# A change to a kernel

A Trainium2 kernel in raw Bass. Each change is traced through the code before it is run; then its result is given, and at the end why.

## The inputs

From the reference program:

~~~python
D_MODEL = 1024
BATCH = 1
SEQ = 512
DEPTH = 2
HEAD_DIM = 64
N_EVEN = (DEPTH + 1) // 2
N_ODD = DEPTH // 2
A_HEADS = D_MODEL // (4 * HEAD_DIM)
B_HEADS = D_MODEL // (2 * HEAD_DIM)
IDX_HEADS = 8
IDX_DIM = 64
TOPK_MAX = 256
C_HEADS = D_MODEL // HEAD_DIM
C_KV_HEADS = C_HEADS // 4
WINDOW = 128
FFN_HIDDEN = ((8 * D_MODEL // 3 + 255) // 256) * 256
Q_BLOCK = 128
NORM_EPS = 1e-6
EVEN_SIZES = (A_HEADS * 2 * HEAD_DIM,
              A_HEADS * 2 * HEAD_DIM,
              A_HEADS * 2 * HEAD_DIM,
              B_HEADS * HEAD_DIM,
              HEAD_DIM,
              HEAD_DIM,
              IDX_HEADS * IDX_DIM,
              IDX_DIM,
              IDX_HEADS)
EVEN_COLS = sum(EVEN_SIZES)
ODD_SIZES = (C_HEADS * HEAD_DIM, C_KV_HEADS * HEAD_DIM, C_KV_HEADS * HEAD_DIM)
ODD_COLS = sum(ODD_SIZES)
N_MIXERS = 2
N_A_LAYERS = (DEPTH + N_MIXERS - 1) // N_MIXERS
N_B_LAYERS = DEPTH // N_MIXERS
SSM_EXPAND = 2
D_INNER = SSM_EXPAND * D_MODEL
def setup_inputs(seed=0):
    out = dict(first_inputs(seed))
    for name, value in second_inputs(seed + 1).items():
        if name != "x":
            out[name + "_2"] = value
    return out
def setup_inputs(seed=0):
    import zlib
    import numpy as np
    out = dict(_drawn_inputs(seed))
    spreads = {}
    factors = {'norm_mix': 2.715,
     'norm_ffn': 4.725,
     'qn_a': 8.0,
     'kn_a': 8.0,
     'lam_q1': 5.867,
     'lam_k1': 8.0,
     'lam_q2': 5.776,
     'lam_k2': 8.0,
     'subln_a': 8.0,
     'qn_b': 8.0,
     'kn_b': 8.0,
     'qn_c': 8.0,
     'kn_c': 8.0,
     'sinks_c': 45.48,
     'cv_norm_2': 68.178,
     'cv_b_pw1_2': 162.968,
     'cv_dw_b_2': 200.0,
     'cv_ln_b_2': 114.229,
     'cv_b_pw2_2': 83.731,
     'ssm_norm_2': 5.618,
     'ssm_conv_b_2': 8.0,
     'ssm_d_2': 57.224,
     'ssm_gate_norm_2': 8.0,
     'cv_ln_g_2': 48.234,
     'ffn_norm_2': 6.909}
    for name, (base, spread) in spreads.items():
        noise = np.random.default_rng([zlib.crc32(name.encode()), seed]).standard_normal(out[name].shape)
        drawn = base * np.exp(spread * noise) if base else spread * noise
        out[name] = __import__('jax').numpy.asarray(drawn.astype(out[name].dtype))
    for name, factor in factors.items():
        out[name] = (out[name] * factor).astype(out[name].dtype)
    return out
~~~

## The kernel

This version passes the check below. Parts that the changes do not touch are left out, as marked.

~~~python
import math
from contextlib import ExitStack
import concourse.bass as bass
from concourse import mybir
ALU = mybir.AluOpType
ACT = mybir.ActivationFunctionType
AX_X = mybir.AxisListType.X
F32 = mybir.dt.float32
F32R = mybir.dt.float32r
P = 128
S = 512
NT = S // P
D = 1024
DC = D // P
HD = 64
F = 2816
FC = F // P
SLOT_W = 256
SLOT_K = 8
A_HEADS, B_HEADS, I_HEADS, C_HEADS, KV_HEADS = 4, 8, 8, 16, 4
TOPK = 128
DI = 2048
# ... lines 23 to 33 left out
AQ, AK, AV, BQ, BK, BV, IQ, IK, IW = 0, 512, 1024, 1536, 2048, 2112, 2176, 2688, 2752
# ... lines 35 to 41 left out
    at, out = 0, {}
# ... lines 43 to 49 left out
def stack_rows():
    at = 0
    for name, n in [("ada_b", 96), ("norm_mix", 16), ("c", 8), ("qk_gain", 6)]:
# ... lines 53 to 55 left out
    at = 128
# ... lines 57 to 63 left out
    at = 256
# ... lines 65 to 68 left out
    ROWS["dw_w"] = 384
stack_rows()
# ... lines 71 to 89 stand in the diff
    order = [("n0", 0, 1), ("even", 13, 13), ("n1", 0, 1), ("n2", 0, 1), ("n3", 0, 1),
             ("n4", 0, 1), ("n5", 0, 1), ("n6", 0, 1), ("ln", 8, 1), ("n7", 0, 1)]
    if sublayers < 8:
        order = order[:order.index((f"n{sublayers}", 0, 1))]
    z = r = 0
    squares, roots = {}, {}
    for name, n, m in order + [("n8", 0, 1)]:
# ... lines 97 to 100 left out
def build(nc, t, out, sublayers=8):
    with ExitStack() as ctx:
# ... lines 103 to 105 left out
        def place(name, shape, dt=F32, offset=None):
            nbytes = 4
            for n in shape[1:]:
                nbytes *= n
            if offset is None:
                offset = base[0]
                base[0] += (nbytes + 31) // 32 * 32
            return nc.alloc_sbuf_tensor_at(name, shape, dt, offset=offset)
# ... lines 114 to 123 left out
        ident = place("ident", [P, P])
# ... lines 125 to 128 left out
        after = place("after", [P, P])
# ... lines 130 to 134 left out
        mod = place("mod", [P, 96])
        cond = place("cond", [P, DC])
# ... lines 137 to 159 left out
        def in_big(name, shape, kb, dt=F32):
            nbytes = 4
            for n in shape[1:]:
                nbytes *= n
            assert kb * KB + nbytes <= big_size, name
            return place(name, shape, dt, offset=big + int(kb * KB))
        x_tok = in_big("x_tok", [P, NT, D], 0)
        rows = in_big("rows", [P, NSTACK, P], 16)
        lam_row = in_big("lam_row", [1, 4, HD], 20)
        lam_prod = in_big("lam_prod", [1, 2, HD], 21)
# ... lines 170 to 177 stand in the diff
        iq = in_big("iq", [P, 4, S], 24)
        bk = in_big("bk", [P, S], 32)
# ... lines 180 to 185 left out
        neg = [in_big(f"neg{j}", [P, 2, S], (68, 84)[j]) for j in range(2)]
        prob = [in_big(f"prob{j}", [P, 2, S], 72 + 4 * j) for j in range(3)]
# ... lines 188 to 194 stand in the diff
        eps_col = {1e-6: place("eps6", [P, 1]), 1e-5: place("eps5", [P, 1])}
        subln_col = place("subln_col", [P, 1])
# ... lines 197 to 232 left out
        bank = [ctx.enter_context(nc.psum_tensor(f"bank{j}", [P, S], F32)) for j in range(8)]
# ... lines 234 to 241 left out
        ada_full = {kb: sem(f"ada_full{kb}") for kb in ADA_EARLY}
        ada_used = sem("ada_used")
        ada_copied = sem("ada_copied")
        ada_col = sem("ada_col")
        ada_added = sem("ada_added")
# ... lines 247 to 289 left out
        idx_summed = sem("idx_summed")
# ... lines 291 to 410 left out
        def dense(d):
            g, r = divmod(d // 2, 5)
# ... lines 413 to 422 left out
        SQ_BASE, ROOT_BASE = square_counts(n_sub)
        block = ctx.enter_context(nc.Block())
        ORDER = ["even", "out0", "gu0", "down0", "odd", "out1", "gu1", "down1", "ssm", "ssm_out", "gu2", "down2",
# ... lines 426 to 433 left out
        def col_range(name, j, n):
# ... lines 435 to 444 stand in the diff
        LATE = {5: 0, 7: 1}
# ... lines 446 to 449 left out
        def ssm_loads(sp, load_slot):
# ... lines 451 to 453 left out
            for g in range(MG):
                at = n + 1 + 5 * g
                for j in range(2):
                    c0 = DI + S * g + SLOT_W * j
                    load_slot(at + j, [(0, w[:, c0:c0 + SLOT_W])])
                c0 = 2 * DI + P * g
                load_slot(at + 2, [(0, w[:, c0:c0 + P]), (P, w[:, c0 + S:c0 + S + P])])
                for j in range(2):
                    c0 = S * g + SLOT_W * j
                    load_slot(at + 3 + j, [(0, w[:, c0:c0 + SLOT_W])])
# ... lines 464 to 466 left out
        def _(sp):
            def row128(ap):
                return ap.rearrange("(r p) -> r p", p=P)
            def load_rows(stack, row, src, signal=params_later):
                n = src.shape[0]
                sp.dma_start(rows[row:row + n, stack, 0:src.shape[1]], src).then_inc(signal, 16)
            load_rows(0, ROWS["c"], row128(t["c"][0]), params_in)
            sp.dma_start(x_tok[:], t["x"][0].rearrange("(t p) d -> p t d", p=P)).then_inc(params_in, 16)
            load_rows(0, ROWS["ada_b"], t["ada_b"].rearrange("l (r p) -> (l r) p", p=P), params_in)
            load_rows(0, ROWS["norm_mix"], t["norm_mix"].rearrange("l (r p) -> (l r) p", p=P), params_in)
            for j, name in enumerate(["qn_a", "kn_a", "qn_b", "kn_b", "qn_c", "kn_c"]):
                r = ROWS["qk_gain"] + j
                sp.dma_start(rows[r:r + 1, 0, :].rearrange("o (a d) -> o a d", a=2),
                             t[name].unsqueeze(1).to_broadcast([1, 2, HD])).then_inc(params_in, 16)
            def later_loads():
                load_rows(1, ROWS["norm_ffn"] - 128, t["norm_ffn"].rearrange("l (r p) -> (l r) p", p=P))
                load_rows(1, ROWS["ffn_norm"] - 128, t["ffn_norm_2"].rearrange("l (r p) -> (l r) p", p=P))
                for name, src in [("cv_norm", "cv_norm_2"), ("cv_b_pw1", "cv_b_pw1_2"), ("cv_dw_b", "cv_dw_b_2"),
                                  ("cv_ln_g", "cv_ln_g_2"), ("cv_ln_b", "cv_ln_b_2"), ("cv_b_pw2", "cv_b_pw2_2"),
                                  ("ssm_norm", "ssm_norm_2"), ("ssm_conv_b", "ssm_conv_b_2")]:
                    load_rows(1, ROWS[name] - 128, row128(t[src][0]))
# ... lines 488 to 495 left out
            def bcast_loads():
                sp.wait_ge(ada_used, 1)
                for j, name in enumerate(["lam_q1", "lam_k1", "lam_q2", "lam_k2"]):
                    sp.dma_start(lam_row[0:1, j, :], t[name]).then_inc(bcast_in, 16)
                for dst, name in [(sink_row, "sinks_c"), (dtb_row, "ssm_dt_bias_2"), (alog_row, "ssm_a_log_2"),
                                  (dskip_row, "ssm_d_2")]:
                    sp.dma_start(dst[:], t[name].partition_broadcast(P)
                                 if len(t[name].shape) == 1 else t[name][0].partition_broadcast(P)).then_inc(bcast_in, 16)
            def load_slot(n, parts):
                if n >= 2:
                    sp.wait_ge(w_split, 2 * (n - 1))
# ... lines 507 to 522 stand in the diff
                def gate_up(i):
                    for j, w in enumerate((wg, wu)):
                        sp.wait_ge(w_split, i * 4 + 2 * (n0 + j - 1))
                        sp.dma_start(w_raw[(n0 + j) % 2][:], w.rearrange("(k p) m -> p k m", p=P)[
                            :, :, bass.ds(i * SLOT_W, SLOT_W)]).then_inc(w_full[(n0 + j) % 2], 16)
                with sp.Fori(0, FC // 2) as i:
                    gate_up(i)
                n0 = SLOT[f"down{f}"]
                with sp.Fori(0, 2) as i:
                    for j in range(6):
                        g, k0 = divmod(j, 3)
                        nk = 8 if k0 < 2 else FC - 16
                        sp.wait_ge(w_split, i * 12 + 2 * (n0 + j - 1))
                        sp.dma_start(w_raw[(n0 + j) % 2][:, 0:nk, :],
                                     wd.rearrange("(k p) m -> p k m", p=P)[
                                         :, 8 * k0:8 * k0 + nk, bass.ds(i * 2 * SLOT_W + g * SLOT_W, SLOT_W)]
                                     ).then_inc(w_full[(n0 + j) % 2], 16)
            we = t["w_in_even"][0]
            even = [[(0, we[:, BK:BK + HD]), (64, we[:, BK:BK + HD]), (128, we[:, IK:IK + HD]), (192, we[:, IK:IK + HD])],
# ... lines 542 to 562 stand in the diff
                load_swiglu(0)
            if n_sub > 2:
# ... lines 565 to 575 left out
            if n_sub > 4:
                ssm_loads(sp, load_slot)
            if n_sub > 5:
                load_swiglu(2)
            if n_sub > 6:
                for j in range(4):
                    for q, c0 in enumerate((256 * j, D + 256 * j)):
                        load_slot(SLOT["cv"] + 2 * j + q, [(0, t["cv_w_pw1_2"][0][:, c0:c0 + 256])])
# ... lines 584 to 587 left out
            sp.wait_ge(out_copied, DC)
            for i in range(NT):
                sp.dma_start(out[0, P * i:P * i + P, :], y_out[:, i, :]).then_inc(out_dma, 16)
            sp.wait_ge(out_dma, 16 * NT)
# ... lines 592 to 602 left out
        def scan_pool(pool):
# ... lines 604 to 606 left out
            def low_half(d):
                n, m = n0 + 3 + d // 2, d % 2
                half = slice(P * m, P * m + P)
# ... lines 610 to 657 left out
        def _(pool):
            step = [0]
            def then(ins):
                step[0] += 1
                ins.then_inc(consts, 1)
                pool.wait_ge(consts, step[0])
            then(pool.memset(ident[:], 0.0))
            then(pool.affine_select(out=ident[:], in_=ident[:], compare_op=ALU.not_equal, fill=1.0, base=0,
                                    pattern=[[-1, P]], channel_multiplier=1))
            then(pool.memset(ones[:], 1.0))
# ... lines 668 to 676 stand in the diff
            then(pool.iota(dist_win[:], pattern=[[-1, 2 * P]], base=P, channel_multiplier=1, allow_small_or_imprecise_dtypes=True))
            then(pool.affine_select(out=upto[:], in_=upto[:], compare_op=ALU.is_ge, fill=0.0, base=0,
                                    pattern=[[1, P]], channel_multiplier=-1))
            then(pool.affine_select(out=after[:], in_=after[:], compare_op=ALU.is_gt, fill=0.0, base=0,
                                    pattern=[[-1, P]], channel_multiplier=1))
            then(pool.affine_select(out=dist[:], in_=dist[:], compare_op=ALU.is_ge, fill=BIG, base=S - P,
                                    pattern=[[-1, S]], channel_multiplier=1))
            then(pool.affine_select(out=dist_win[:], in_=dist_win[:], compare_op=ALU.is_ge, fill=BIG, base=P,
                                    pattern=[[-1, 2 * P]], channel_multiplier=1))
            then(pool.affine_select(out=dist_win[:], in_=dist_win[:], compare_op=ALU.is_gt, fill=BIG, base=0,
                                    pattern=[[1, 2 * P]], channel_multiplier=-1))
            assert step[0] == N_CONSTS, step[0]
            def odd_units():
                n0, U = SLOT["odd"], O_UNITS
                def low_half(j):
                    n, m = o_slot(j)
                    n += 2
                    half = slice(P * m, P * m + P)
                    pool.wait_ge(w_rounded, 2 * n + m + 1)
                    pool.tensor_tensor(w_lo[n % 2][:, :, half], w_raw[n % 2][:, :, half], w_hi[n % 2][:, :, half].bitcast(F32),
                                       ALU.subtract).then_inc(w_split, 1)
                def even_out(u):
# ... lines 699 to 702 left out
                    pool.tensor_tensor(p, p, pinv[:, e:e + 2].unsqueeze(2).to_broadcast([P, 2, w]), ALU.mult).then_inc(o_evened, 1)
# ... lines 704 to 708 left out
            def low_part(n, parity, nk, width):
                for m in range(2):
                    half = slice(width // 2 * m, width // 2 * m + width // 2)
                    pool.wait_ge(w_rounded, n * 2 + (m + 1))
                    pool.tensor_tensor(w_lo[parity][:, 0:nk, half], w_raw[parity][:, 0:nk, half],
                                       w_hi[parity][:, 0:nk, half].bitcast(F32), ALU.subtract).then_inc(w_split, 1)
# ... lines 715 to 783 left out
        def ssm_pe(pe, take, freed, one_cm, slot_cm, h_chunk, follows):
# ... lines 785 to 792 left out
            def turn(d):
# ... lines 794 to 796 left out
                src = tmp[d % 2] if kind == "x" else b_cm[g % 2]
# ... lines 798 to 1052 left out
        def _(pe):
            freed = [None] * 8
            def take(b, by, count):
                if freed[b] is not None:
                    pe.wait_ge(*freed[b])
                freed[b] = (by, count)
                return bank[b]
# ... lines 1060 to 1114 left out
            def norm_sums(nn):
# ... lines 1116 to 1123 left out
                for i in range(NT):
                    tok = slice(P * i, P * i + P)
# ... lines 1126 to 1128 left out
            def spread(nn):
                pe.wait_ge(rinv_ready, ROOT_BASE[f"n{nn}"] + 1)
                take(4, h_scaled, H_BASE[nn] + DC)
                for i in range(NT):
                    ins = pe.matmul(bank[4][:, P * i:P * i + P], norm_col[:, i:i + 1].to_broadcast([P, P]), ident[:],
                                    start=True, stop=True)
                ins.then_inc(rinv_spread, 1)
            def h_chunk(nh):
                def wait(k):
                    if nh in LATE:
                        pe.wait_ge(xg_ready, DC * LATE[nh] + k + 1)
# ... lines 1140 to 1167 stand in the diff
            pe.transpose(bank[5][:, 0:n], rows[0:n, 0, :], ident[0:n, 0:n]).then_inc(rows_t, 1)
            freed[5] = (cols_ready, 1)
            for c in range(DC):
                take(c % 4, x_ready, c + 1)
                for i in range(NT):
                    ins = pe.transpose(bank[c % 4][:, P * i:P * i + P], x_tok[:, i, P * c:P * c + P], ident[:])
                ins.then_inc(x_t, 1)
# ... lines 1175 to 1184 stand in the diff
                pe.wait_ge(params_later, 16 * N_LATER_LOADS)
                take(5, cols_ready, NSTACK)
                for s in range(1, NSTACK):
                    n = STACK_ROWS[s]
                    ins = pe.transpose(bank[5][:, P * (s - 1):P * (s - 1) + n], rows[0:n, s, :], ident[0:n, 0:n])
# ... lines 1190 to 1193 left out
            def project(parts, nh, base_slot, qk_sq0, qk_root0, qk0, plain0, after_slot=None, mid_slot=None):
# ... lines 1195 to 1273 left out
            def swiglu(f, nh, then_norm):
# ... lines 1275 to 1284 left out
                def gate_up(i):
                    for j, (by, c0) in enumerate((gate_freed, (gated, m0 + AHEAD))):
                        pe.wait_ge(by, i * 2 + c0)
# ... lines 1288 to 1314 left out
            def attention():
# ... lines 1316 to 1328 left out
                def turn(n):
                    diff, i, q, w = att_unit(n)
                    pe.wait_ge(p_scaled, n + 1)
                    src = prob[n % 3]
# ... lines 1333 to 1363 left out
                def tile_back(k):
                    pe.wait_ge(yb_scaled, k + 1)
                    take(5, yb_ready, k + 1)
                    for c in range(4):
# ... lines 1368 to 1375 stand in the diff
                        turn(s - LAG)
# ... lines 1377 to 1379 left out
                    elif n < N_UNITS and n % 4 == 3 and n >= 0:
# ... lines 1381 to 1389 stand in the diff
                w = P * (i + 1)
                take(b, idx_relu, v + 1)
                lo = HD * (h % 2)
# ... lines 1393 to 1399 stand in the diff
                    pe.wait_ge(plain_copied, 7)
                    for v in range(4 * (s - 4), 4 * (s - 4) + 4):
# ... lines 1402 to 1409 stand in the diff
            out_project(SLOT["out0"], 8, lambda k: h_hi[:, k, :], lambda k: h_lo[:, k, :],
# ... lines 1411 to 1433 left out
        def ssm_act(act, round_half):
# ... lines 1435 to 1438 left out
            act.activation(root[0][:], bank[7][:], ACT.Copy).then_inc(dt_cm_in, 1)
# ... lines 1440 to 1453 left out
            def copy_out(d):
# ... lines 1455 to 1459 left out
                act.activation(out_, bank[3][:].rearrange("p (i q) -> p i q", q=P), ACT.Copy).then_inc(conv_copied, 1)
# ... lines 1461 to 1521 left out
        def odd_act(act, round_half):
            n0, U = SLOT["odd"], O_UNITS
            def square(j):
# ... lines 1525 to 1529 left out
                if j >= KV_HEADS:
                    act.activation(cq[:, j - 4, :], bank[O_BANK[j]][:], ACT.Copy, scale=qk_gain[:, 4:5]).then_inc(o_copied, 1)
# ... lines 1532 to 1555 left out
            def copy_turned(u):
# ... lines 1557 to 1560 left out
                act.activation(o_pt[i][:, 0:w // P, :, hp % 2, :].rearrange("p b t q -> p t b q"),
                               bank[5][:, 0:2 * w].rearrange("p (t b q) -> p t b q", t=2, q=P), ACT.Copy).then_inc(o_ptcopied, 1)
            def round_y(u):
# ... lines 1564 to 1567 left out
                act.activation(oy_hi[:, 2 * g:2 * g + 2, P * i:P * i + P], bank[2][:, 0:2 * P].rearrange("p (h q) -> p h q", q=P),
                               ACT.Copy).then_inc(o_yhi, 1)
# ... lines 1570 to 1602 left out
        def _(act):
            chain = [0]
            def link(ins):
                chain[0] += 1
                ins.then_inc(act_chain, 1)
                act.wait_ge(act_chain, chain[0])
# ... lines 1609 to 1613 left out
            def round_half(n, m):
# ... lines 1615 to 1617 left out
                half = slice(half_w * m, half_w * m + half_w)
# ... lines 1619 to 1624 left out
                act.activation(w_hi[n % 2][:, 0:nk, half], w_raw[n % 2][:, 0:nk, half], ACT.Copy).then_inc(w_rounded, 1)
# ... lines 1626 to 1631 left out
            def gained(nn, c0, c1):
# ... lines 1633 to 1635 left out
                for c in range(c0, c1):
                    act.activation(h_hi[:, c, :], x_cm[:, c, :], ACT.Copy, scale=col(name, at + c)).then_inc(xg_rounded, 1)
# ... lines 1638 to 1665 left out
            def project(parts, base_slot, sq0, root0, qk0, dests, after_slot=None, mid_slot=None):
# ... lines 1667 to 1679 left out
                for s, part in enumerate(parts):
# ... lines 1681 to 1694 left out
                    for m in range(2):
                        b = (2 * s + m) % 4
                        act.wait_ge(w_used, 2 * n + m + 1)
                        if part[m] in ("q", "qk"):
# ... lines 1699 to 1702 left out
                            if part[m] == "q":
                                to, g = (bq[:, qk - 1, :], 2) if qk <= 4 else (aq[:, qk - 5, :], 0)
                                act.activation(to, bank[b][:], ACT.Copy, scale=qk_gain[:, g:g + 1]).then_inc(q_copied, 1)
# ... lines 1706 to 1719 left out
            def attention():
                def turned_copy(n):
                    diff, i, q, w = att_unit(n)
                    act.wait_ge(p_turned, n + 1)
                    if diff:
                        if n >= 2:
                            act.wait_ge(pv_done, n - 1)
                        act.activation(prob_t[n % 2][:, 0:w], bank[4][:, 0:w], ACT.Copy).then_inc(pt_copied, 1)
# ... lines 1728 to 1755 left out
                def dsa_high(d):
                    i = DSA_TILES[d]
                    act.wait_ge(pv_done, N_DIFF + d + 1)
                    act.activation(h_hi[:, 4:8, P * i:P * i + P], bank[6][:].rearrange("p (c q) -> p c q", q=P), ACT.Copy
                                   ).then_inc(y_rounded, 1)
# ... lines 1761 to 1770 stand in the diff
                        square_y((s - 8) // 4)
                    if s == 22:
# ... lines 1773 to 1779 left out
            def swiglu(f, nn, then_norm):
                m0, n0 = FC * f, SLOT[f"gu{f}"]
                def round_in_loop(i, j, m):
                    par = (n0 + j) % 2
                    half = slice(P * m, P * m + P)
# ... lines 1785 to 1787 left out
                    act.activation(w_hi[par][:, :, half], w_raw[par][:, :, half], ACT.Copy).then_inc(w_rounded, 1)
                with act.Fori(0, FC // 2) as i:
# ... lines 1790 to 1798 left out
                    for q in range(2):
                        round_in_loop(i, 1, q)
                        act.wait_ge(gated, i * 2 + (m0 + q + 1 + AHEAD))
                        act.activation(a_hi[:, bass.ds(i * 2 + q, 1), :], tmp[q][:].unsqueeze(1), ACT.Copy
                                       ).then_inc(a_rounded, 1)
                round_and_square(SLOT[f"down{f}"], 3, then_norm)
            def round_slots(base, n):
                for j in range(n):
# ... lines 1807 to 1818 stand in the diff
                act.wait_ge(x_t, c + 1)
                act.activation(x_cm[:, c, :], bank[c % 4][:], ACT.Copy).then_inc(x_ready, 1)
            norm_squares(0)
            rms("n0", (x_sq_summed, 1), D, NORM_EPS[0])
            round_slots(-2, 2)
            norm(0)
            def even_dest(s, m):
                if s == 0:
                    act.activation(ik[:], bank[1][:], ACT.Copy).then_inc(plain_copied, 1)
                elif s == 1:
                    if m == 0:
                        act.activation(score[:, 0, :], bank[2][:], ACT.Copy).then_inc(bv_cm_in, 1)
                elif s in (2, 3):
                    if s == 2 and m == 0:
                        act.wait_ge(bv_turned, 1)
                        v = bank[3][:].rearrange("p (i w) -> p i w", i=NT)
                        act.activation(bv[:], v[:, :, 0:HD], ACT.Copy).then_inc(plain_copied, 1)
                        act.activation(iw[:], v[:, :, P - I_HEADS:P], ACT.Copy, scale=I_HEADS ** -0.5
                                       ).then_inc(plain_copied, 1)
                    c = 2 * (s - 2) + m
                    act.activation(iq[:, c, :], bank[(2 * s + m) % 4][:], ACT.Copy).then_inc(plain_copied, 1)
                else:
                    v = bank[(2 * s + m) % 4][:].rearrange("p (i w) -> p i w", i=2)
# ... lines 1842 to 1848 stand in the diff
                if not 4 <= s < 10:
                    return
                for v in range(4 * (s - 4), 4 * (s - 4) + 4):
                    i, h = idx_units[v]
                    act.wait_ge(idx_summed, v + 1)
                    if v >= 2:
                        act.wait_ge(idx_added, v - 1)
                    w = P * (i + 1)
# ... lines 1857 to 1864 stand in the diff
            round_and_square(SLOT["out0"], 1, follows(1))
            if n_sub > 1:
# ... lines 1867 to 1882 left out
            if n_sub > 6:
# ... lines 1884 to 1911 left out
                for c in range(DC):
# ... lines 1913 to 1916 left out
                    act.activation(ln_hi[:, c, :], stage[c % 4][:], ACT.Copy).then_inc(h_rounded, 1)
# ... lines 1918 to 1922 left out
        def ssm_dve(dve, link):
# ... lines 1924 to 1926 left out
            dve.tensor_tensor(dt_tok[:], bank[6][:].rearrange("p (i w) -> p i w", i=NT)[:, :, P - MH:P], bc_tile(dtb_row[:]),
                              ALU.add).then_inc(dt_step, 1)
# ... lines 1929 to 1965 left out
            def weights(u):
                for q in range(2):
# ... lines 1968 to 1970 left out
                    dve.tensor_tensor(e, e, cb_mask[u % 2][:].unsqueeze(1).to_broadcast([P, 4, P]), ALU.mult).then_inc(mix_ready, 1)
# ... lines 1972 to 1985 left out
            def carry_state(u):
# ... lines 1987 to 1996 left out
                else:
                    dve.tensor_tensor(state[:], state[:], bank[4][:], ALU.add).then_inc(st_done, 1)
# ... lines 1999 to 2039 left out
        def cv_dve(dve, link):
# ... lines 2041 to 2043 left out
            def own_taps(c):
# ... lines 2045 to 2056 left out
                dve.tensor_tensor(v, bank[6 + c % 2][:], v, ALU.add).then_inc(taps_done, 1)
            def glu_pair(j):
                for c in (2 * j, 2 * j + 1):
                    dve.wait_ge(sig_done, c + 1)
                    dve.scalar_tensor_tensor(out=u_pad[:, c, pad:pad + S], in0=bank[c % 2][:], scalar=col("cv_b_pw1", c),
                                             in1=tmp[c % 2][:], op0=ALU.add, op1=ALU.mult).then_inc(glu_done, 1)
# ... lines 2063 to 2070 left out
            for c in range(DC):
                dve.scalar_tensor_tensor(out=v_cm[:, c, :], in0=bank[4][:], scalar=-1.0 / D, in1=v_cm[:, c, :],
                                         op0=ALU.mult, op1=ALU.add).then_inc(centred, 1)
# ... lines 2074 to 2142 left out
        def _(dve):
            chain = [0]
            def link(ins):
                chain[0] += 1
                ins.then_inc(dve_chain, 1)
                dve.wait_ge(dve_chain, chain[0])
            def rinv_recip(nn):
                dve.wait_ge(root_done, ROOT_BASE[f"n{nn}"] + 1)
# ... lines 2151 to 2177 left out
            def norm(nn):
# ... lines 2179 to 2182 left out
                def low_chunk(c, src):
                    if nn < 4:
                        return dve.scalar_tensor_tensor(
                            out=h_lo[:, c, :], in0=src[:], scalar=mod[:, SHIFT_COL[nn] + c:SHIFT_COL[nn] + c + 1],
                            in1=h_hi[:, c, :].bitcast(F32), op0=ALU.add, op1=ALU.subtract)
                    return dve.tensor_tensor(h_lo[:, c, :], src[:], h_hi[:, c, :].bitcast(F32), ALU.subtract)
                norm_scale(rinv_cols(nn), scale_chunk, low_chunk)
            def final_norm():
# ... lines 2191 to 2196 left out
                    if c >= 2:
                        out_copy(c - 2)
# ... lines 2199 to 2211 stand in the diff
                dve.wait_ge(rinv_ready, r + 1)
                dve.scalar_tensor_tensor(out=dst, in0=bank[b][:], scalar=g, in1=root[r % 2][:], op0=ALU.mult, op1=ALU.mult
                                         ).then_inc(qk_normed, 1)
            def add_squares(nn, c0, c1):
                for c in range(max(c0, 1), min(c1, DC - 1)):
# ... lines 2217 to 2219 left out
                    dve.tensor_tensor(tmp[0][:], tmp[0][:], sq[c % 2][:], ALU.add).then_inc(x_sq_added, 1)
            def gained_low(nn, c0, c1):
                name, at = NORM_GAIN[nn]
                for c in range(c0, c1):
# ... lines 2224 to 2226 left out
            def x_add(x0, gates, then_norm, bias=False, last_slots=lambda m: 0):
                for m in range(4):
                    if m >= 1:
                        add_squares(then_norm, 2 * m - 2, 2 * m)
                    for q in range(2):
                        c = 2 * m + q
                        dve.wait_ge(w_used, 2 * last_slots(m) + q + 1)
                        dve.scalar_tensor_tensor(out=x_cm[:, c, :], in0=bank[c % 4][:], scalar=gates(c), in1=x_cm[:, c, :],
                                                 op0=ALU.add if bias else ALU.mult, op1=ALU.add).then_inc(x_ready, 1)
# ... lines 2236 to 2238 left out
            def swiglu(f, gate, nn=None):
# ... lines 2240 to 2269 left out
                for m in range(4):
                    if m >= 1:
                        add_squares(then_norm, 2 * m - 2, 2 * m)
                    for q in range(2):
                        c = 2 * m + q
                        dve.wait_ge(w_used, 2 * (n0 + 3 * m + 2) + q + 1)
                        if gate is None:
                            dve.tensor_tensor(x_cm[:, c, :], bank[c % 4][:], x_cm[:, c, :], ALU.add).then_inc(x_ready, 1)
                        else:
                            dve.scalar_tensor_tensor(out=x_cm[:, c, :], in0=bank[c % 4][:], scalar=mod[:, gate + c:gate + c + 1],
                                                     in1=x_cm[:, c, :], op0=ALU.mult, op1=ALU.add).then_inc(x_ready, 1)
# ... lines 2281 to 2285 left out
            dve.tensor_copy(cols[:, 0:n], bank[5][:, 0:n]).then_inc(cols_ready, 1)
            dve.wait_ge(cols_ready, 1)
# ... lines 2288 to 2294 stand in the diff
            for j in range(6):
                ins = dve.tensor_scalar(qk_gain[:, j:j + 1], col("qk_gain", j), -(HD ** -0.5) if j % 2 == 0 else 1.0, None,
                                        ALU.mult)
            link(ins)
            def later_params():
# ... lines 2300 to 2303 left out
                dve.tensor_reduce(lam_sum[:], lam_prod[:], AX_X, ALU.add).then_inc(lam_s, 1)
                dve.wait_ge(lam_s, 3)
                link(dve.tensor_tensor(lam_val[:], lam_exp[0:1, 1:2], lam_exp[0:1, 0:1], ALU.subtract))
                dve.tensor_scalar(lam_val[:], lam_val[:], -LAM_INIT, None, ALU.add).then_inc(lam_s, 1)
# ... lines 2308 to 2315 left out
                link(dve.tensor_scalar(neg_sink[:], sink_row[:], -1.0, None, ALU.mult))
            dve.wait_ge(ada_added, ADA_FIRST)
# ... lines 2318 to 2325 left out
            idx_units = [(i, h) for i in range(1, NT) for h in range(I_HEADS)]
# ... lines 2327 to 2396 left out
            def attention():
# ... lines 2398 to 2400 left out
                def bias(n):
# ... lines 2402 to 2406 left out
                    jq, c0 = q_cols(n)
# ... lines 2408 to 2441 left out
                for s in range(ATT_STEPS):
# ... lines 2443 to 2453 left out
                    if s in (29, 31, 33, 35):
# ... lines 2455 to 2463 stand in the diff
            dve.wait_ge(gains_ready, 2)
            x_add(8, lambda c: mod[:, 16 + c:17 + c], 1, last_slots=lambda m: SLOT["out0"] + m)
# ... lines 2466 to 2468 left out
            if n_sub > 2:
                norm(2)
                odd_dve(dve, link)
                x_add(24, lambda c: mod[:, 64 + c:65 + c], 3, last_slots=lambda m: SLOT["out1"] + m)
# ... lines 2473 to 2475 left out
            if n_sub > 4:
                norm(4)
                ssm_dve(dve, link)
                for m in range(4):
                    if m >= 1:
                        add_squares(5, 2 * m - 2, 2 * m)
                    for q in range(2):
                        c = 2 * m + q
                        dve.wait_ge(w_used, 2 * (SLOT["ssm_out"] + OUT_LAST[m]) + q + 1)
                        dve.tensor_tensor(x_cm[:, c, :], bank[c % 4][:], x_cm[:, c, :], ALU.add).then_inc(x_ready, 1)
# ... lines 2486 to 2518 left out
~~~

## The check

Each version is built for the chip and then run in the instruction-level simulator with its race detector on. The run must end, and the outputs must be finite and agree with the reference within bounds. A version can fail by a data race, a semaphore race, a deadlock, NaN or inf, wrong values, a read of memory that it has not written, or a refusal by the build. The simulator fills memory that was never written with NaN and refuses most reads of bytes that still belong to an earlier tile. The race detector takes semaphore waits and drains, with what follows from them, as order. Queue order serves between TensorE's matmuls and transposes, except in the row-tile case below; on another engine it does not order a compute instruction's write after an earlier compute instruction's read, whatever the distance. It also counts as data races, when nothing orders them, two engines on one PSUM bank and 32-partition quadrant, reads included; two matmuls from different row tiles of one tiling mode into one bank and quadrant; and two Pool instructions in which different Q7 cores both read or both write the same 16 partitions, the cores being counted from each operand's start partition. A wait on an engine's compute instruction covers its earlier compute instructions. Most reads of SBUF or PSUM bytes last written under another tensor's name are refused, padding included.

## Change 1, to the kernel above

~~~diff
--- before.py
+++ after.py
@@ -71,19 +71,20 @@
 NSTACK = 5
 N_FIRST_LOADS = 10
 N_LATER_LOADS = 16
-ADA_BLOCKS, ADA_FIRST, ADA_PROJ = 24, 4, 16
+ADA_TILES, ADA_W = 8, 1024
+ADA_BLOCKS, ADA_FIRST, ADA_PROJ = 12, 2, 8
 ADA_EARLY = [20, 46, 50, 72, 76, 80, 84, 24, 28, 32, 36, 40, 56, 60, 64, 68]
 ADA_MIDDLE = [46, 50, 72, 76, 80, 84]
 ADA_LATE = [46, 50, 24, 28]
 def ada_places():
     order = list(ADA_EARLY)
-    while len(order) < 4 * ADA_PROJ:
-        order.append(ADA_MIDDLE[(len(order) - 4 * ADA_FIRST) % len(ADA_MIDDLE)])
-    while len(order) < 4 * ADA_BLOCKS:
-        order.append(ADA_LATE[(len(order) - 4 * ADA_PROJ) % len(ADA_LATE)])
+    while len(order) < ADA_TILES * ADA_PROJ:
+        order.append(ADA_MIDDLE[(len(order) - ADA_TILES * ADA_FIRST) % len(ADA_MIDDLE)])
+    while len(order) < ADA_TILES * ADA_BLOCKS:
+        order.append(ADA_LATE[(len(order) - ADA_TILES * ADA_PROJ) % len(ADA_LATE)])
     return order
 ADA_PLACES = ada_places()
-N_CONSTS = 20
+N_CONSTS = 15
 AHEAD = 2
 STACK_ROWS = [ROWS["rows0"], ROWS["rows1"], ROWS["rows2"], 128, (TAPS - 16) * DC]
 def square_counts(sublayers):
@@ -170,8 +171,8 @@
         lam_sum = in_big("lam_sum", [1, 2], 22)
         lam_exp = in_big("lam_exp", [1, 2], 22.5)
         lam_val = in_big("lam_val", [1, 1], 23)
-        ada_w = {kb: in_big(f"ada_w{kb}", [P, 4, SLOT_W], kb) for kb in ADA_EARLY}
-        ada_row = in_big("ada_row", [P, 2 * SLOT_W], 54)
+        ada_w = {kb: in_big(f"ada_w{kb}", [P, ADA_W], kb) for kb in ADA_EARLY}
+        ada_row = in_big("ada_row", [P, ADA_W // 4], 54)
         aq = in_big("aq", [P, 4, S], 0)
         ak = in_big("ak", [P, 4, S], 8)
         bq = in_big("bq", [P, 4, S], 16)
@@ -188,7 +189,6 @@
         prob_t = [in_big(f"prob_t{j}", [P, S], 56 + 2 * j) for j in range(2)]
         pt_at = {0: (8, 10), 1: (0, 4), 2: (36, 56), 3: (0, 8)}
         prob_tt = {i: [in_big(f"prob_tt{i}_{j}", [P, i + 1, 4, P], pt_at[i][j]) for j in range(2)] for i in range(NT)}
-        ada_pick = place("ada_pick", [P, 1])
         spare = place("spare", [P, 1])
         norm_col = place("norm_col", [P, NT])
         stage = tmp + sq
@@ -435,10 +435,13 @@
             r = ROWS[name] + j
             return cols[:, r:r + n]
         idx_units = [(i, h) for i in range(1, NT) for h in range(I_HEADS)]
-        def ada_half(g, half):
-            v = 2 * g + half
+        def ada_tile(v):
             kb = ADA_PLACES[v]
             return kb, [u for u in range(v) if ADA_PLACES[u] == kb]
+        def ada_columns_of(ap):
+            return ap.rearrange("p (j c) -> p c j", c=2)
+        def ada_turned():
+            return bank[7][:, ADA_W // 4:ADA_W // 2].rearrange("p (c j r) -> p c j r", c=2, j=4)[:, :, :, 0]
         def h_made():
             return H_BASE[8]
         H_BASE = {0: 0, 1: 8, 2: 16, 3: 24, 4: 32, 6: 40, "ln": 48, 8: 56}
@@ -507,16 +510,15 @@
                 for at, src in parts:
                     sp.dma_start(w_raw[n % 2][:, 0:src.shape[0] // P, at:at + src.shape[1]],
                                  src.rearrange("(k p) m -> p k m", p=P)).then_inc(w_full[n % 2], 16)
-            def load_ada(g):
-                l, c0 = divmod(g * SLOT_W, 6 * D)
-                for half in range(2):
-                    buf, users = ada_half(g, half)
-                    if users:
-                        sp.wait_ge(ada_used, users[-1] + 1)
-                    if 2 * g + half >= 4 * ADA_PROJ and buf in (24, 28):
-                        sp.wait_ge(idx_summed, len(idx_units))
-                    src = t["ada_w"][l, 512 * half:512 * half + 512, c0:c0 + SLOT_W]
-                    sp.dma_start(ada_w[buf][:], src.rearrange("(k p) m -> p k m", p=P)).then_inc(ada_full[buf], 16)
+            def load_ada(v):
+                b, k = divmod(v, ADA_TILES)
+                l, c0 = divmod(b * ADA_W, 6 * D)
+                buf, users = ada_tile(v)
+                if users:
+                    sp.wait_ge(ada_used, users[-1] + 1)
+                if v >= ADA_TILES * ADA_PROJ and buf in (24, 28):
+                    sp.wait_ge(idx_summed, len(idx_units))
+                sp.dma_start(ada_w[buf][:], t["ada_w"][l, P * k:P * k + P, c0:c0 + ADA_W]).then_inc(ada_full[buf], 16)
             def load_swiglu(f):
                 wg, wu, wd = FFN_W[f]
                 n0 = SLOT[f"gu{f}"]
@@ -542,21 +544,21 @@
                     [(0, we[:, BV:BV + P - I_HEADS]), (P - I_HEADS, we[:, IW:IW + I_HEADS])]]
             for c0 in (IQ, BQ, AQ, AK, AV):
                 even += [[(0, we[:, c0 + 256 * j:c0 + 256 * j + 256])] for j in range(2)]
-            for g in range(5):
-                load_ada(g)
+            for v in range(10):
+                load_ada(v)
             for n in range(2):
                 load_slot(n, even[n])
-            for g in range(5, 2 * ADA_FIRST):
-                load_ada(g)
+            for v in range(10, ADA_TILES * ADA_FIRST):
+                load_ada(v)
             even += [[(0, t["w_out"][0][:, 256 * m:256 * m + 256])] for m in range(4)]
             for n in range(N_EVEN):
                 load_slot(n + 2, even[n + 2])
                 if n == 0:
                     later_loads()
-                for g in range(2):
-                    load_ada(2 * ADA_FIRST + 2 * n + g)
-            for g in range(2 * ADA_PROJ, 2 * ADA_BLOCKS):
-                load_ada(g)
+                for v in range(4):
+                    load_ada(ADA_TILES * ADA_FIRST + 4 * n + v)
+            for v in range(ADA_TILES * ADA_PROJ, ADA_TILES * ADA_BLOCKS):
+                load_ada(v)
             for m in range(2, 4):
                 load_slot(SLOT["out0"] + m, even[SLOT["out0"] + m])
             if n_sub > 1:
@@ -668,9 +670,6 @@
             then(pool.memset(head_ones[:], 0.0))
             then(pool.memset(head_ones[0:HD, 0:HD], 1.0))
             then(pool.memset(head_ones[HD:P, HD:P], 1.0))
-            then(pool.memset(ada_pick[:], 0.0))
-            for j in range(4):
-                then(pool.memset(ada_pick[32 * j:32 * j + 1, :], 1.0))
             then(pool.memset(upto[:], 1.0))
             then(pool.memset(after[:], 1.0))
             then(pool.iota(dist[:], pattern=[[-1, S]], base=S - P, channel_multiplier=1, allow_small_or_imprecise_dtypes=True))
@@ -1140,28 +1139,23 @@
                     else:
                         pe.wait_ge(h_ready, H_BASE[nh] + k + 1)
                 return wait
-            def ada_rows(g, half):
-                buf, users = ada_half(g, half)
-                if g % 2 == 0 and half == 0:
-                    take(7, ada_copied, g // 2 + 1)
-                    if g >= 2:
-                        pe.wait_ge(ada_added, g // 2)
+            def ada_rows(v):
+                b, k = divmod(v, ADA_TILES)
+                buf, users = ada_tile(v)
+                w = ADA_W // 4
+                if k == 0 and b >= 1:
+                    pe.wait_ge(ada_added, b)
                 pe.wait_ge(ada_full[buf], 16 * (len(users) + 1))
-                at = SLOT_W * (g % 2)
                 for j in range(4):
-                    ins = pe.matmul(bank[7][32 * j:32 * j + 32, at:at + SLOT_W],
-                                    cond[:, 4 * half + j:4 * half + j + 1].to_broadcast([P, 32]), ada_w[buf][:, j, :],
-                                    start=half == 0, stop=half == 1)
+                    ins = pe.matmul(bank[7][32 * j:32 * j + 32, 0:w], cond[:, k:k + 1].to_broadcast([P, 32]),
+                                    ada_w[buf][:, w * j:w * j + w], start=k == 0, stop=k == ADA_TILES - 1)
                 ins.then_inc(ada_used, 1)
             def ada_columns(b):
                 pe.wait_ge(ada_copied, b + 1)
-                for j in range(4):
-                    ins = pe.matmul(bank[7][:, j:j + 1], ada_row[:, P * j:P * j + P], ada_pick[:], start=True, stop=True)
+                for c in range(2):
+                    at = ADA_W // 4 + P * c
+                    ins = pe.transpose(bank[7][:, at:at + P], ada_row[:, P * c:P * c + P], ident[:])
                 ins.then_inc(ada_col, 1)
-            def ada_block(b):
-                for g in (2 * b, 2 * b + 1):
-                    for half in range(2):
-                        ada_rows(g, half)
             pe.wait_ge(consts, 2)
             pe.wait_ge(params_in, 16 * N_FIRST_LOADS)
             n = STACK_ROWS[0]
@@ -1175,10 +1169,11 @@
             pe.wait_ge(consts, N_CONSTS)
             pe.wait_ge(cond_ready, 1)
             for b in range(ADA_FIRST):
-                if b == 2:
+                if b == 1:
                     norm_sums(0)
-                ada_block(b)
-                if b == 2:
+                for k in range(ADA_TILES):
+                    ada_rows(ADA_TILES * b + k)
+                if b == 1:
                     spread(0)
                 ada_columns(b)
             def later_rows():
@@ -1368,8 +1363,8 @@
                         ins = pe.transpose(bank[5][:, P * c:P * c + P], y_raw[k][:, P * c:P * c + P], ident[:])
                     ins.then_inc(y_turned, 1)
                 for s in range(ATT_STEPS):
-                    if s % 3 == 0 and s // 3 <= ADA_BLOCKS - ADA_PROJ:
-                        ada_columns(ADA_PROJ + s // 3 - 1)
+                    if s % 6 == 0 and s // 6 <= ADA_BLOCKS - ADA_PROJ:
+                        ada_columns(ADA_PROJ + s // 6 - 1)
                     if s < N_UNITS:
                         scores(s)
                     if LAG <= s < N_UNITS + LAG:
@@ -1381,9 +1376,9 @@
                         dsa_values((n - N_DIFF) // 4)
                     if s in (27, 29, 31, 33):
                         tile_back((s - 27) // 2)
-                    if s % 3 < 2 and s // 3 < ADA_BLOCKS - ADA_PROJ:
-                        for half in range(2):
-                            ada_rows(2 * (ADA_PROJ + s // 3) + s % 3, half)
+                    if s % 3 < 2 and s // 6 < ADA_BLOCKS - ADA_PROJ:
+                        for v in range(2):
+                            ada_rows(ADA_TILES * ADA_PROJ + 4 * (s // 3) + 2 * (s % 3) + v)
             def index_scores(v):
                 i, h = idx_units[v]
                 b = 5 + v % 2
@@ -1393,7 +1388,8 @@
                 pe.matmul(bank[b][:, 0:w], iq[lo:lo + HD, h // 2, P * i:P * i + P], ik[lo:lo + HD, 0:w],
                           start=True, stop=True).then_inc(idx_summed, 1)
             def after_even(s):
-                ada_block(ADA_FIRST + s)
+                for v in range(4):
+                    ada_rows(ADA_TILES * ADA_FIRST + 4 * s + v)
                 if s == 2:
                     later_rows()
                 if 4 <= s < 10:
@@ -1402,8 +1398,10 @@
                         index_scores(v)
             EVEN_PARTS = [("qk", "plain"), ("bv",), ("plain", "plain"), ("plain", "plain"), ("q", "q"), ("q", "q"),
                           ("q", "q"), ("q", "q"), ("qk", "qk"), ("qk", "qk"), ("tok", 256), ("tok", 256)]
-            project(EVEN_PARTS, 0, 0, SQ_BASE["even"], ROOT_BASE["even"], 0, 0, after_even,
-                    lambda s: ada_columns(ADA_FIRST + s - 1))
+            def within_even(s):
+                if s % 2 == 0:
+                    ada_columns(ADA_FIRST + s // 2 - 1)
+            project(EVEN_PARTS, 0, 0, SQ_BASE["even"], ROOT_BASE["even"], 0, 0, after_even, within_even)
             attention()
             freed[7] = (ada_added, ADA_BLOCKS)
             follows = lambda k: k if n_sub > k else 8
@@ -1761,10 +1759,10 @@
                 for s in range(ATT_STEPS):
                     if LAG <= s < N_UNITS + LAG:
                         turned_copy(s - LAG)
-                    if s % 3 == 0 and s // 3 <= ADA_BLOCKS - ADA_PROJ:
-                        ada_take(ADA_PROJ + s // 3 - 1)
-                    if s % 3 == 2 and s // 3 < ADA_BLOCKS - ADA_PROJ:
-                        ada_copy(ADA_PROJ + s // 3)
+                    if s % 6 == 0 and s // 6 <= ADA_BLOCKS - ADA_PROJ:
+                        ada_take(ADA_PROJ + s // 6 - 1)
+                    if s % 6 == 5 and s // 6 < ADA_BLOCKS - ADA_PROJ:
+                        ada_copy(ADA_PROJ + s // 6)
                     if s < N_UNITS:
                         exps(s)
                     if s in (8, 12, 16, 20):
@@ -1807,12 +1805,13 @@
                     for m in range(2):
                         round_half(base + j + 2, m)
             def ada_copy(b):
-                act.wait_ge(ada_used, 4 * b + 4)
+                act.wait_ge(ada_used, ADA_TILES * (b + 1))
                 act.wait_ge(ada_col, b)
-                act.activation(ada_row[:], bank[7][:], ACT.Copy).then_inc(ada_copied, 1)
+                act.activation(ada_row[:], bank[7][:, 0:ADA_W // 4], ACT.Copy).then_inc(ada_copied, 1)
             def ada_take(b):
                 act.wait_ge(ada_col, b + 1)
-                act.activation(mod[:, 4 * b:4 * b + 4], bank[7][:, 0:4], ACT.Copy).then_inc(ada_added, 1)
+                act.activation(ada_columns_of(mod[:, ADA_TILES * b:ADA_TILES * b + ADA_TILES]), ada_turned(), ACT.Copy
+                               ).then_inc(ada_added, 1)
             act.wait_ge(cols_ready, 1)
             act.activation(cond[:], col_range("c", 0, DC), ACT.Silu).then_inc(cond_ready, 1)
             for c in range(DC):
@@ -1842,7 +1841,8 @@
                     act.activation(av[:, 2 * m:2 * m + 2, 256 * (s - 10):256 * (s - 10) + 256], v, ACT.Copy
                                    ).then_inc(plain_copied, 1)
             def index_relu(s):
-                ada_copy(ADA_FIRST + s)
+                if s % 2 == 1:
+                    ada_copy(ADA_FIRST + s // 2)
                 if s == 2:
                     act.wait_ge(lam_s, 2)
                     act.activation(lam_exp[:], lam_sum[:], ACT.Exp).then_inc(lam_s, 1)
@@ -1857,8 +1857,10 @@
                     act.activation(neg[0][:, v % 2, 0:w], bank[5 + v % 2][:, 0:w], ACT.Relu, scale=HD ** -0.5
                                    ).then_inc(idx_relu, 1)
             EVEN = [("qk", "plain"), ("bv",), ("plain", "plain"), ("plain", "plain")] + [("q", "q")] * 4 + [("qk", "qk")] * 2 + [("tok",), ("tok",)]
-            project(EVEN, 0, SQ_BASE["even"], ROOT_BASE["even"], 0, even_dest, index_relu,
-                    lambda s: ada_take(ADA_FIRST + s - 1))
+            def within_even(s):
+                if s % 2 == 0:
+                    ada_take(ADA_FIRST + s // 2 - 1)
+            project(EVEN, 0, SQ_BASE["even"], ROOT_BASE["even"], 0, even_dest, index_relu, within_even)
             act.wait_ge(w_used, 2 * N_EVEN)
             attention()
             follows = lambda k: k if n_sub > k else 8
@@ -2199,13 +2201,13 @@
                 out_copy(DC - 2)
                 out_copy(DC - 1)
             def ada_copy(b):
-                dve.wait_ge(ada_used, 4 * b + 4)
+                dve.wait_ge(ada_used, ADA_TILES * (b + 1))
                 dve.wait_ge(ada_col, b)
-                dve.tensor_copy(ada_row[:], bank[7][:]).then_inc(ada_copied, 1)
+                dve.tensor_copy(ada_row[:], bank[7][:, 0:ADA_W // 4]).then_inc(ada_copied, 1)
             def ada_add(b):
                 dve.wait_ge(ada_col, b + 1)
-                dve.tensor_tensor(mod[:, 4 * b:4 * b + 4], bank[7][:, 0:4], col_range("ada_b", 4 * b, 4), ALU.add
-                                  ).then_inc(ada_added, 1)
+                dve.tensor_tensor(ada_columns_of(mod[:, ADA_TILES * b:ADA_TILES * b + ADA_TILES]), ada_turned(),
+                                  ada_columns_of(col_range("ada_b", ADA_TILES * b, ADA_TILES)), ALU.add).then_inc(ada_added, 1)
             def qk_norm(j, r, b, g, dst):
                 dve.wait_ge(root_done, r + 1)
                 dve.reciprocal(root[r % 2][:], root[r % 2][:]).then_inc(rinv_ready, 1)
@@ -2288,7 +2290,7 @@
             dve.wait_ge(cond_ready, 1)
             add_squares(0, 1, DC - 1)
             for b in range(ADA_FIRST):
-                if b == 2:
+                if b == 1:
                     rinv_recip(0)
                 ada_copy(b)
                 ada_add(b)
@@ -2455,9 +2457,9 @@
                         back_low((s - 29) // 2)
             attention()
             dve.wait_ge(ada_added, ADA_BLOCKS)
-            late = slice(4 * ADA_FIRST, 4 * ADA_BLOCKS)
-            link(dve.tensor_tensor(mod[:, late], mod[:, late], col_range("ada_b", 4 * ADA_FIRST, 4 * (ADA_BLOCKS - ADA_FIRST)),
-                                   ALU.add))
+            late = slice(ADA_TILES * ADA_FIRST, ADA_TILES * ADA_BLOCKS)
+            link(dve.tensor_tensor(mod[:, late], mod[:, late],
+                                   col_range("ada_b", ADA_TILES * ADA_FIRST, ADA_TILES * (ADA_BLOCKS - ADA_FIRST)), ALU.add))
             make_gain(1, 32, "norm_ffn", 0)
             make_gain(2, 48 + 8, "norm_mix", 8)
             make_gain(3, 48 + 32, "norm_ffn", 8).then_inc(gains_ready, 1)
~~~

### Trace

**Step 1. Hunks in order.**
- Constants: 24 blocks of 512 columns become 12 of 1024; ADA_TILES=8, ADA_W=1024; FIRST 2, PROJ 8; N_CONSTS 20 to 15.
- `ada_w` becomes [P,1024]; `ada_row` becomes [P,256] at 54 KB.
- `ada_pick` is removed from the placements.
- Helpers `ada_tile`, `ada_columns_of`, `ada_turned` (bank 7, columns 256:512).
- `load_ada(v)`: one 128-row by 1024-column tile; ada_used, ada_full, idx_summed. Its calls are renumbered.
- Pool: five ada_pick memsets go.
- PE: `ada_rows(v)`, `ada_columns(b)` by two transposes; `take(7, ...)` goes; start loop, attention and after_even rescheduled.
- ACT: attention schedule, `ada_copy`, `ada_take`, `index_relu`, `within_even`.
- DVE: `ada_copy`, `ada_add`, the start loop at b==1, the late bias slice.

**Step 2. Do buffer places shift?** Old limits were 4*16=64 and 4*24=96, with the middle offset at 4*4=16. New limits are 8*8=64, 8*12=96 and 8*2=16. ADA_PLACES is therefore the same list, and each `ada_w` is still 4096 bytes per partition. `ada_row` shrinks from 2 KB to 1 KB, inside 54..56. No place overlaps anew.

**Step 3. Loads.** The first calls load v=0..9, then 10..15; the old ones loaded 5*2=10, then 6 more. For each n the calls load 16+4n..16+4n+3, for n up to 11 ending at 63 if N_EVEN is 12, as the twelve parts say. Then 64..95. The waits `ada_used, users[-1] + 1` keep one increment per tile, since `ins.then_inc(ada_used, 1)` fires once per `ada_rows`. `bcast_loads` waits ada_used 1, which is tile 0 in buffer 20, the one under lam_row. For v=95: b=11, k=7, divmod(11264, 6144) gives l=1, c0=5120; columns end at 6144. In bounds.

**Step 4. Are the products right?** Tile k holds rows 128k..128k+127 of ada_w, and the matmul uses `cond[:, k:k + 1]`, chunk k of c. Product j takes columns 256j..256j+255 into partitions 32j..32j+31, columns 0:256. It starts at k=0 and stops at k=7, so a group of eight adds over all of c. Each quadrant holds 32 equal rows. The old kernel left four partial sums and summed them through ada_pick; that sum is no longer needed.

**Step 5. Can one start flag clear another group's bits?** The Trainium skill's PSUM page makes the zero region the bank times the quadrants written. The four j go to four quadrants, each with one group, so their starts do not meet. The transposes do write all quadrants of bank 7, so one inside a group would matter. In the projections, rows at even s are k=0..3 of block 2+s/2, and at odd s k=4..7. `within_even` issues columns only at even s, in the slot's middle, before `after_even(s)` by its name. At s=2: columns(2), then block 3's k=0..3; block 2 ended at s=1. In attention `ada_columns` runs at s=0,6,12,18,24 ahead of that step's rows. Rows: s=0 gives 64,65; s=1 66,67; s=3 68,69; s=4 70,71; s=22 gives 64+28+2, that is 94 and 95. Every group is complete before its transpose, and no group is open across one.

**Step 6. Does the transposed read pick the right elements?** Transpose c writes bank column 256+128c+r, partition p, from ada_row[r, 128c+p]. `ada_turned` takes r=32j: value for block column 256j+128c+p. The mod column for it is 2j+c. `"p (j c) -> p c j"` with c=2 gives address 2j+c at index (c,j), the same [P,2,4] shape. The ada_b operand is rearranged alike. All orders agree, and 8*12=96 fills mod.

**Step 7. Operand legality.** The transposes are fp32 from SBUF with the fp32 `ident`, 128 by 128, into one bank. DVE `ada_add` has one PSUM input and one SBUF input, fp32. ACT reads PSUM and writes mod with steps inside the partition. `ada_copy` reads columns 0:256 on all 128 partitions, all written by the four j. The transposes read all of ada_row, all written by the copy; columns 256:512 are written before `ada_turned`. No unwritten bytes are read.

**Step 8. Does dropping `take(7, ...)` lose an order?** Row writes of b≥1 wait `pe.wait_ge(ada_added, b)`, the signal of the read of block b-1's turned columns, which is later on the same engine than the copy. `ada_columns` waits `ada_copied, b + 1` as well. Block 0 has no printed earlier user of bank 7: the opening transposes use banks 5 and 0..3. After attention `freed[7] = (ada_added, ADA_BLOCKS)` sets the record explicitly. Whether norm_sums names bank 7 is in lines left out; it still runs between two blocks as before.

**Step 9. Start loop, semaphore values.** b=0: PE used to 8; DVE copy(0) waits 8 and col 0; columns(0) waits copied 1; add(0) waits col 1 and gives added 1. b=1: PE does norm_sums, then rows 8..15 after added 1; DVE does rinv_recip(0) after add(0), PE spread follows its signal, then DVE copy(1) at used 16. The recip needs PE's sums, issued before the rows, and the spread needs only the recip. No cycle.

**Step 10. Projections and attention, semaphore values.** s=0: block 2 waits added 2, given by DVE. s=1: ACT copy(2) waits used 24 and col 2. s=2: PE columns(2) waits copied 3; ACT take(2) waits col 3, giving added 3 for block 3's rows. s=11: copy(7), used 64. Attention s=0: columns(7), take(7), added 8, then tile 64. s=5: copy(8) at used 72, reached at PE's s=4. s=6: columns(8) needs copied 9. s=23: copy(11) at 96; s=24: take(11), added 12, matching DVE's final wait. ada_row is rewritten only after `ada_col, b`. At an s=0 mid call the columns of block 1 would repeat; the old lambda would equally have repeated block 3, and project's guard is in left-out lines. A project that called mid at s=0 would have raised ada_col once too often in the passing kernel, so the printed counts show the call begins at s=1.

**Step 11. Constants and bias.** Removed Pool instructions: one memset and a loop of four, five in all; 20-5=15, matching the assert. No printed line reads ada_pick now. First columns: 2*8=16, as 4*4; the late slice is 16:96 with 80 bias columns.

**Step 12. Weighing.** No fault was found. The riskiest new access is the transpose into bank 7 beside the accumulating rows; the wait on `ada_copied, b + 1`, with `ada_added, b` for the next block and the even-s schedule, closes it. What remains is left-out code that might count in old blocks. The forecast is a pass.

Verdict before the run: it passes the check (chance of passing: 88 in 100).

### Result

The version passed the check. It also gave the right result on a Trainium2 chip.

## Why change 1 passed

A near version failed with a data race:

~~~text
PsumBankConflict: PSUM bank conflict (core 0): DVE READ(bank7) and the earlier PE WRITE(bank7) both use PSUM bank 7, partitions 0-31, and nothing orders them: the earlier instruction is PE instruction #76 and engine DVE is only synchronized with PE instructions through #67.
Prior Instruction I-2224 :  PE Matmult wait:S[ada_full28]>=16 out=[dt.float32@bank7_set:[[512, 32], [1, 256]]] in=[dt.float32@ada_w28_106_set:[[1024, 128], [1, 256]], dt.float32@cond_67_set:[[8, 128], [0, 32]]] start_tensor_calc=True stop_tensor_calc=False tile_size=(128, 32) tile_position=(0, 0) 
[cut]
~~~

From that version to this one:

~~~diff
--- before.py
+++ after.py
@@ -1144,6 +1144,6 @@
                 buf, users = ada_tile(v)
                 w = ADA_W // 4
-                if k == 0:
-                    take(7, ada_copied, b + 1)
+                if k == 0 and b >= 1:
+                    pe.wait_ge(ada_added, b)
                 pe.wait_ge(ada_full[buf], 16 * (len(users) + 1))
                 for j in range(4):
@@ -1153,6 +1153,4 @@
             def ada_columns(b):
                 pe.wait_ge(ada_copied, b + 1)
-                if b >= 1:
-                    pe.wait_ge(ada_added, b)
                 for c in range(2):
                     at = ADA_W // 4 + P * c
~~~

The easiest place to break is bank 7 between two blocks: DVE, or later ACT, still reads block b-1's turned columns (256:512) while PE starts block b's rows (0:256). Different columns do not help: the check and the Trainium skill's PSUM page count a collision per bank and quadrant. The line that holds it is `pe.wait_ge(ada_added, b)` at `k == 0`. `ada_added` is raised by the read of the turned columns itself, and that read comes after the same block's copy on the same engine, so both are covered.

The near version had `take(7, ada_copied, b + 1)` there. From block 1 on, it waits for the copy of block b-1 only, and that copy precedes the transposes and their read. Its `ada_added` wait stood in `ada_columns`, after the rows. The message fits: ada_w28 is the ninth place, so v=8, block 1, k=0, with `start_tensor_calc=True` and tile_position (0, 0), that is j=0. The DVE read is likely `ada_add(0)`, whose wait on `ada_col` reaches PE only through #67, likely block 0's last transpose; #76 is later and unordered.

The trace in hindsight. Step 8 decided it: it asked what dropping `take(7, ...)` loses and closed it with `pe.wait_ge(ada_added, b)`, noting that the awaited read is later than the copy on its engine. The near run shows that this wait is needed.

Steps 5, 9 and 10 rest partly on left-out lines: where `project` calls its mid and after functions, that it skips the mid call at s=0, and what `norm_sums` does. Step 3 took twelve for N_EVEN from the parts, and step 8 left open whether `norm_sums` names bank 7. The pass settles these doubts for the simulator, and the right result on the chip agrees with it.

To carry over. When results and their later rearranged copy share one PSUM bank, check that the next block's first matmul waits for the last read of that bank, not for an earlier copy; disjoint columns do not separate the accesses.
